# A change to a kernel

A Trainium2 kernel in Tile. Each change is traced through the code before it is run; then its result is given, and at the end why.

## The inputs

From the reference program:

~~~python
D_MODEL = 2048
BATCH = 1
SEQ = 512
DEPTH = 1
CONV_WIDTH = D_MODEL // 2
CONV_KERNEL = 31
POOL_WIDTH = D_MODEL // 2
POOL_WINDOWS = (2, 4, 8, 16)
N_POOL_GROUPS = len(POOL_WINDOWS)
POOL_GROUP = POOL_WIDTH // N_POOL_GROUPS
POOL_OUT_GROUP = D_MODEL // N_POOL_GROUPS
MAX_WINDOW = max(POOL_WINDOWS)
N_BRANCHES = 2
IN_COLS = 2 * CONV_WIDTH + POOL_WIDTH + N_BRANCHES * D_MODEL
FFN_HIDDEN = int(math.ceil(8 * D_MODEL / 3 / 256)) * 256
DEEPNORM_ALPHA = (2.0 * DEPTH) ** 0.25
DEEPNORM_BETA = (8.0 * DEPTH) ** -0.25
LN_EPS = 1e-5
kernel_name = "hybrid_conv_pool_gated_deepnorm"
_first_inputs = setup_inputs
_narrow_inputs = setup_inputs
_drawn_inputs = setup_inputs
def setup_inputs(seed: int = 0) -> dict:
    key = jax.random.key(seed)
    ks = jax.random.split(key, 17)
    L, D = DEPTH, D_MODEL
    f32 = jnp.float32
    nrm = lambda k, shape, s: jax.random.normal(k, shape, f32) * s
    return {
        "x": jax.random.normal(ks[0], (BATCH, SEQ, D), f32),
        "w_in": nrm(ks[1], (L, D, IN_COLS), D ** -0.5),
        "dw_kernel": nrm(ks[2], (L, CONV_KERNEL, CONV_WIDTH), CONV_KERNEL ** -0.5),
        "dw_bias": nrm(ks[3], (L, CONV_WIDTH), 0.02),
        "conv_ln_g": 1.0 + nrm(ks[4], (L, CONV_WIDTH), 0.02),
        "conv_ln_b": nrm(ks[5], (L, CONV_WIDTH), 0.02),
        "w_conv_out": nrm(ks[6], (L, CONV_WIDTH, D), CONV_WIDTH ** -0.5),
        "w_pool": nrm(ks[7], (L, N_POOL_GROUPS, POOL_GROUP, POOL_OUT_GROUP), POOL_GROUP ** -0.5),
        "pool_scale": 1.0 + nrm(ks[8], (L, D), 0.02),
        "w_out": nrm(ks[9], (L, D, D), D ** -0.5 * DEEPNORM_BETA),
        "ln1_g": 1.0 + nrm(ks[10], (L, D), 0.02),
        "ln1_b": nrm(ks[11], (L, D), 0.02),
        "w_ffn_in": nrm(ks[12], (L, D, 2 * FFN_HIDDEN), D ** -0.5),
        "w_ffn_out": nrm(ks[13], (L, FFN_HIDDEN, D), FFN_HIDDEN ** -0.5 * DEEPNORM_BETA),
        "ln2_g": 1.0 + nrm(ks[14], (L, D), 0.02),
        "ln2_b": nrm(ks[15], (L, D), 0.02),
    }
def setup_inputs(seed=0):
    import zlib
    import numpy as np
    out = dict(_first_inputs(seed))
    spreads = {}
    factors = {'dw_bias': 8.0,
     'conv_ln_g': 8.0,
     'conv_ln_b': 8.0,
     'pool_scale': 8.0,
     'ln1_g': 2.75,
     'ln1_b': 2.788,
     'ln2_g': 2.782,
     'ln2_b': 2.75}
    for name, (base, spread) in spreads.items():
        noise = np.random.default_rng([zlib.crc32(name.encode()), seed]).standard_normal(out[name].shape)
        drawn = base * np.exp(spread * noise) if base else spread * noise
        out[name] = __import__('jax').numpy.asarray(drawn.astype(out[name].dtype))
    for name, factor in factors.items():
        out[name] = (out[name] * factor).astype(out[name].dtype)
    return out
def setup_inputs(seed=0):
    out = dict(_narrow_inputs(seed))
    wider = {'conv_ln_g': 4.59, 'conv_ln_b': 4.26, 'pool_scale': 3.69, 'ln2_g': 3.12, 'ln2_b': 3.13}
    for name, times in wider.items():
        mean = out[name].mean()
        out[name] = (mean + times * (out[name] - mean)).astype(out[name].dtype)
    return out
def setup_inputs(seed=0):
    import zlib
    import numpy as np
    out = dict(_drawn_inputs(seed))
    spreads = {}
    factors = {}
    for name, (base, spread) in spreads.items():
        noise = np.random.default_rng([zlib.crc32(name.encode()), seed]).standard_normal(out[name].shape)
        drawn = base * np.exp(spread * noise) if base else spread * noise
        out[name] = __import__('jax').numpy.asarray(drawn.astype(out[name].dtype))
    for name, factor in factors.items():
        out[name] = (out[name] * factor).astype(out[name].dtype)
    return out
~~~

## The kernel

This version passes the check below. Parts that the changes do not touch are left out, as marked.

~~~python
from contextlib import ExitStack
import numpy as np
import concourse.bass as bass
import concourse.tile as tile
from concourse import mybir
from concourse._compat import with_exitstack
from concourse.masks import make_identity
F32 = mybir.dt.float32
F32R = mybir.dt.float32r
I32 = mybir.dt.int32
AF = mybir.ActivationFunctionType
ALU = mybir.AluOpType
PSUM = bass.MemoryType.PSUM
DRAM = bass.MemoryType.DRAM
P = 128
D = 2048
S = 512
H = S // 2
CW = 1024
TAPS = 31
HID = 5632
WINDOWS = (2, 4, 8, 16)
ALPHA = 2.0 ** 0.25
EPS = 1e-5
KT = D // P
# ... lines 26 to 33 stand in the diff
C_DWB = C_DW + 8 * TAPS
C_CG = C_DWB + 8
C_CB = C_CG + 8
C_PS = C_CB + 8
C_G1 = C_PS + 16
C_B1 = C_G1 + 16
# ... lines 40 to 49 stand in the diff
    pp = ctx.enter_context(tc.tile_pool(name="ps", bufs=8, space=PSUM))
    def pair(dt=F32, shape=(2, 512)):
# ... lines 52 to 57 stand in the diff
    make_identity(nc, ident)
    pr = const.tile([P, C_END], F32, name="pr")
    def col(c):
        return pr[:, c:c + 1]
    def f32(t):
        return t.bitcast(F32)
# ... lines 64 to 74 stand in the diff
    def stretch(ap, *lead):
        at = len(blocks)
        blocks.extend(ap[lead + (g,)] for g in range(ap.shape[len(lead)]))
        return at
    use = {}
    for g in range(4):
        use["glu", g] = stretch(w1, g)
    for g in range(PLAIN):
        use["gate", g] = stretch(w1, 4 + g)
    strassen = []
    strassen_order = [8, 9] + list(range(PLAIN, 8))
    for i, g in enumerate(strassen_order):
        use["gate", g] = stretch(wgs, i)
    strassen.append(range(use["gate", strassen_order[0]], len(blocks)))
    for g in range(4):
        use["yc", g] = stretch(wconv, g)
        use["yp", g] = stretch(wpool, g)
    for c in range(2):
        use["out", c] = stretch(wout, c)
# ... lines 94 to 105 stand in the diff
            use["fo", r, c] = len(blocks)
            blocks.extend(wfo[c, g] for g in range(g0, g0 + n))
        g0 += n
    def in_strassen(n):
        return any(n in r for r in strassen)
# ... lines 111 to 175 stand in the diff
    def spread(items, n):
        return [items[i * len(items) // n:(i + 1) * len(items) // n] for i in range(n)]
    def channel_major(at, n_blocks, hi, lo, ps=None, half=None, during=()):
        ps = ps or [bank() for _ in range(4)]
        sl = slice(0, 512) if half is None else slice(H * half, H * half + H)
        during = spread(during, n_blocks)
        for g in range(n_blocks):
            for f in during[g]:
                f()
            wh, wl = weights(at + g)
            for k in range(2):
                kt = 2 * g + k
                for c in range(4):
                    cs = slice(c * P, (c + 1) * P)
                    first = g == 0 and k == 0
                    last = g == n_blocks - 1 and k == 1
                    o = ps[c][:, sl]
                    nc.tensor.matmul(o, lhsT=wh[:, k, cs], rhs=hi[kt], start=first, stop=False)
                    nc.tensor.matmul(o, lhsT=wh[:, k, cs], rhs=lo[kt], start=False, stop=False)
                    nc.tensor.matmul(o, lhsT=wl[:, k, cs], rhs=hi[kt], start=False, stop=last)
        return ps
    def position_major(at, n_blocks, hi, lo, tbs, during=()):
        ps = {t: bank() for t in tbs}
        during = spread(during, n_blocks)
        for g in range(n_blocks):
            for f in during[g]:
                f()
            wh, wl = weights(at + g)
            for k in range(2):
                kt = 2 * g + k
                for t in tbs:
                    ts = slice(t * P, (t + 1) * P)
                    first = g == 0 and k == 0
                    last = g == n_blocks - 1 and k == 1
                    nc.tensor.matmul(ps[t], lhsT=hi[kt][:, ts], rhs=wh[:, k, :], start=first, stop=False)
                    nc.tensor.matmul(ps[t], lhsT=hi[kt][:, ts], rhs=wl[:, k, :], start=False, stop=False)
                    nc.tensor.matmul(ps[t], lhsT=lo[kt][:, ts], rhs=wh[:, k, :], start=False, stop=last)
        return ps
    def mean_rstd(stats):
        mv = small.tile([P, 2], F32, name="mv")
        nc.vector.bn_aggr(mv, stats)
        v = small.tile([P, 1], F32, name="v")
        nc.vector.tensor_scalar(v, mv[:, 1:2], EPS, None, op0=ALU.add)
        i = small.tile([P, 1], I32, name="i")
        nc.vector.tensor_scalar(i, v.bitcast(I32), 1, None, op0=ALU.logical_shift_right)
        vs = small.tile([P, 3], F32, name="vs")
        for k, f in enumerate((64.0, 16.0, 4.0)):
            nc.vector.tensor_scalar(vs[:, k:k + 1], v, f, None, op0=ALU.mult)
        y = small.tile([P, 1], F32, name="y")
        nc.vector.tensor_scalar(y.bitcast(I32), i, -1.0, float(0x5F3759DF - (3 << 23) - (1 << 31)),
                                op0=ALU.mult, op1=ALU.add)
        for k in range(3):
            t = small.tile([P, 1], F32, name="t")
            nc.vector.scalar_tensor_tensor(t, y, vs[:, k:k + 1], y, op0=ALU.mult, op1=ALU.mult)
            y2 = small.tile([P, 1], F32, name="y")
            nc.vector.scalar_tensor_tensor(y2, t, -3.0, y, op0=ALU.add, op1=ALU.mult)
# ... lines 232 to 234 left out
    def load_x(g):
        t = pair()
        for k in (0, 1) if g == 0 else (slice(0, 2),):
            nc.scalar.dma_start(t[:, k], xT[:, 2 * g:2 * g + 2][:, k])
        x_raw.append(t)
    def split_x(g):
        if g == 5:
            nc.scalar.dma_start(pr, prm)
        while len(x_raw) < min(KT // 2, g + 3):
            load_x(len(x_raw))
        h, l = pair(F32R), pair(F32R)
        for k in (0, 1) if g == 0 else (slice(0, 2),):
            if g == 0:
                nc.vector.tensor_copy(h[:, k], x_raw[g][:, k])
            else:
                nc.scalar.copy(h[:, k], x_raw[g][:, k])
            nc.vector.tensor_tensor(l[:, k], x_raw[g][:, k], f32(h[:, k]), op=ALU.subtract)
        xh.extend(halves([h]))
        xl.extend(halves([l]))
    def conv_taps(u, c):
# ... lines 255 to 257 left out
        def tap(s):
            nc.vector.scalar_tensor_tensor(acc[:, s:], u[:, :S - s], col(C_DW + c * TAPS + TAPS - 1 - s),
                                           acc[:, s:], op0=ALU.mult, op1=ALU.add)
        background.append(first)
        for s in range(1, TAPS):
            background.append(lambda s=s: tap(s))
# ... lines 264 to 270 left out
    for g in range(4):
        ps = channel_major(use["glu", g], 8, xh, xl, during=[lambda i=i: split_x(i) for i in range(8)] if g == 0 else ())
        u, acc = pair(), pair()
        for i in range(2):
            sg = unit()
            nc.scalar.activation(sg, ps[2 + i], AF.Sigmoid)
            nc.vector.tensor_tensor(u[:, i], ps[i], sg, op=ALU.mult)
            conv_taps((u[:, i], acc[:, i]), 2 * g + i)
        conv.extend(halves([acc]))
    gates = [[dram.tile([P, 2, 512], F32, name=f"gate{g}_{i}") for i in range(2)] for g in range(10)]
    acts = [dram.tile([P, 2, 512], F32, name=f"conv{i}") for i in range(4)]
    def take(t):
        r = pair()
# ... lines 284 to 286 left out
    def pool_pair(i):
# ... lines 288 to 292 left out
        def double():
            s, q, u = state
            n = pair()
            nc.vector.tensor_tensor(n[:, :, q:], s[:, :, q:], s[:, :, :S - q], op=ALU.add)
            nc.vector.tensor_copy(n[:, :, :q], s[:, :, :q])
            state[:] = n, 2 * q, u
        def finish():
            s, _, u = state
            for k in range(2):
                nc.vector.tensor_tensor(s[:, k, :w - 1], s[:, k, :w - 1],
                                        pr[:, C_RC + 16 * i:C_RC + 16 * i + w - 1], op=ALU.mult)
            nc.vector.scalar_tensor_tensor(s, s, 1.0 / w, u, op0=ALU.mult, op1=ALU.subtract)
            pooled[i] = [halves([t]) for t in split(s)]
        return [start] + [double] * (w.bit_length() - 1) + [finish]
    normed = {}
    def norm_conv(t):
        ts = slice(t * P, (t + 1) * P)
        b2 = [bank(), bank()]
        st = small.tile([P, 2, 6], F32, name="cst")
        for h in range(2):
            for c in range(4):
                nc.tensor.transpose(b2[h][:, c * P:(c + 1) * P], conv[4 * h + c][:, ts], ident)
            nc.vector.bn_stats(st[:, h, :], b2[h])
        mu, rs = mean_rstd(st)
        nm = small.tile([P, 1], F32, name="nm")
        nc.vector.scalar_tensor_tensor(nm, mu, -1.0, rs, op0=ALU.mult, op1=ALU.mult)
        for h in range(2):
            if t % 2 == 0:
                normed[t // 2, h] = pair()
            nc.scalar.activation(normed[t // 2, h][:, t % 2], b2[h], AF.Identity, bias=nm, scale=rs)
    def swish(c):
        s = pair()
        for i in range(2):
            b = bank()
            ks = slice((2 * c + i) % 4 * P, (2 * c + i) % 4 * P + P)
            for t in range(TB):
                nc.tensor.transpose(b[:, t * P:(t + 1) * P], normed[t // 2, c // 2][:, t % 2, ks], ident)
            nc.scalar.activation(s[:, i], b, AF.Silu, bias=col(C_CB + 2 * c + i), scale=col(C_CG + 2 * c + i))
        nc.gpsimd.dma_start(acts[c], s)
    sums_x, raw_x = {}, {}
    def load_sum_x(i):
        if i not in raw_x:
            raw_x[i] = pair(), pair()
            for j, r in zip((i, i + 4), raw_x[i]):
                nc.scalar.dma_start(r, xT[:, 2 * j:2 * j + 2])
    def sum_x(i):
        load_sum_x(i)
        r1, r2 = raw_x.pop(i)
        a11, a21, a12, a22 = (r[:, :, H * h:H * h + H] for r in (r1, r2) for h in range(2))
        for o, a, b, op in ((a22, a21, a22, ALU.add), (a21, a11, a21, ALU.subtract),
                            (a11, a22, a11, ALU.subtract), (a12, a12, a11, ALU.subtract)):
            nc.vector.tensor_tensor(o, a, b, op=op)
        sums_x[i] = split(r1), split(r2)
    def operand_x(n, g, j):
        if n in (1, 2, 4):
            kt, at = 2 * g + j + (0 if n == 1 else 8), (H if n == 4 else 0)
            return (t[kt][:, at:at + H] for t in (xh, xl))
        r, at = {6: (0, 0), 7: (0, H), 3: (1, 0), 5: (1, H)}[n]
        return (t[:, j, at:at + H] for t in sums_x[g][r])
    def products(ns, w, g, ps, operand):
        for n in ns:
            wh, wl = w[n]
            for j in range(2):
                h, l = operand(n, g, j)
                for p in range(2):
                    cs = slice(p * P, (p + 1) * P)
                    o = ps[n][:, p * H:(p + 1) * H]
                    first, last = g == 0 and j == 0 and p == 0, g == 3 and j == 1 and p == 1
# ... lines 361 to 368 stand in the diff
        lambda: (norm_conv(2), norm_conv(3), load_sum_x(0)),
        lambda: (swish(0), swish(1), load_sum_x(1)), lambda: (swish(2), swish(3), sum_x(0)),
        lambda: (load_sum_x(2), sum_x(1)), lambda: (load_sum_x(3), sum_x(2)), lambda: sum_x(3), lambda: None]
    for g in range(PLAIN):
        pg = channel_major(use["gate", g], 8, xh, xl, during=during[g])
        for i in range(2):
            m = pair()
            for k in range(2):
                nc.scalar.activation(m[:, k], pg[2 * i + k], AF.Sigmoid)
            nc.gpsimd.dma_start(gates[g][i], m)
    taken = {}
    def strassen_gates(s, during=()):
        ns = (1, 2, 6, 7, 3, 5, 4)
        ps = {n: bank() for n in ns}
        during = spread(during, 4)
        for g in range(4):
            for f in during[g]:
                f()
            products(ns, weights(use["gate", s] + g), g, ps, operand_x)
        a, b, c11, c12 = (unit() for _ in range(4))
        nc.scalar.copy(a, ps[1])
        add(c11, ps[2], a)
        add(a, ps[6], a)
        add(b, ps[7], a)
        add(c12, ps[3], a)
        add(c12, ps[5], c12)
        add(a, ps[5], b)
        add(b, ps[4], b)
        for t, i, h in ((c11, 0, 0), (c12, 1, 0), (a, 1, 1), (b, 0, 1)):
            if s < 8:
                nc.scalar.activation(t, t, AF.Sigmoid)
            nc.gpsimd.dma_start(gates[s][i][:, :, h * H:h * H + H], t.rearrange("p (k s) -> p k s", k=2))
    def take_gate(g):
        taken["gate", g] = [take(gates[g][i]) for i in range(2)]
    ah, al = [], []
    def take_act_conv(c):
        taken["conv", c] = take(acts[c])
    def split_act_conv(c):
        h, l = split(taken["conv", c])
        ah.extend(halves([h]))
        al.extend(halves([l]))
    last = (lambda: None, lambda: take_act_conv(0), lambda: (split_act_conv(0), take_act_conv(1)),
            lambda: (split_act_conv(1), take_act_conv(2)))
    for s in strassen_order:
        strassen_gates(s, last if s == strassen_order[-1] else ())
    mh, ml = [], []
    for g in range(4):
        during = [lambda: take_gate(g), lambda: None, lambda: take_gate(4 + g), lambda: None]
        if g == 0:
            during[:2] = lambda: (split_act_conv(2), take_act_conv(3)), lambda: (split_act_conv(3), take_gate(g))
        pools = spread(pool_pair(g), 3) + [[]]
        during = [lambda d=d, fs=fs: [f() for f in [d] + fs] for d, fs in zip(during, pools)]
        pc = channel_major(use["yc", g], 4, ah, al, during=during)
        for c, m in enumerate(halves(taken["gate", g])):
            nc.vector.tensor_tensor(m, pc[c], m, op=ALU.mult)
        py = channel_major(use["yp", g], 1, *pooled[g])
        for c, m in enumerate(halves(taken["gate", 4 + g])):
            nc.vector.scalar_tensor_tensor(m, py[c], col(C_PS + 4 * g + c), m, op0=ALU.mult, op1=ALU.mult)
        for m, mc in zip(taken["gate", 4 + g], taken["gate", g]):
            nc.vector.tensor_tensor(m, m, mc, op=ALU.add)
            h, l = split(m)
            mh.extend(halves([h]))
            ml.extend(halves([l]))
    hp = {}
    kept = [[dram.tile([P, 2, 512], F32, name=f"kept{t}_{i}") for i in range(2)] for t in range(TB)]
    st1 = [const.tile([P, NCH, 6], F32, name=f"st1_{t}") for t in range(TB)]
    def load_residual(i):
        for t in range(TB):
            r = pair()
            nc.scalar.dma_start(r, x[t * P:(t + 1) * P, i * 1024:(i + 1) * 1024].rearrange("p (c n) -> p c n", c=2))
            hp[t, 2 * i], hp[t, 2 * i + 1] = halves([r])
            hp[t, "pair", i] = r
    def residual(t, c, ps):
        nc.vector.scalar_tensor_tensor(hp[t, c], hp[t, c], ALPHA, ps, op0=ALU.mult, op1=ALU.add)
        nc.vector.bn_stats(st1[t][:, c, :], hp[t, c])
    af, ahi, alo = {}, {}, {}
    def norm1(t):
        mr = []
        half, at = t // 2, t % 2 * P
        def stats():
            mr.extend(mean_rstd(st1[t]))
        def chunk(c):
            nc.vector.tensor_scalar(hp[t, c], hp[t, c], mr[0], mr[1], op0=ALU.subtract, op1=ALU.mult)
            b = bank()
            for k in range(4):
                ks = slice(k * P, (k + 1) * P)
                nc.tensor.transpose(b[:, ks], hp[t, c][:, ks], ident)
            parts = half == 0 or c > 1
            if t % 2 == 0:
                af[half, c] = pair(shape=(4, H))
                if parts:
                    ahi[half, c], alo[half, c] = pair(F32R, (4, H)), pair(F32R, (4, H))
            h4 = af[half, c][:, :, at:at + P]
            if c % 2:
                for k in range(4):
                    kt = 4 * c + k
                    nc.scalar.activation(h4[:, k], b[:, k * P:(k + 1) * P], AF.Identity,
                                         bias=col(C_B1 + kt), scale=col(C_G1 + kt))
            else:
                g, beta = (pr[:, a + 4 * c:a + 4 * c + 4].unsqueeze(2).broadcast_to([P, 4, P]) for a in (C_G1, C_B1))
                nc.vector.tensor_tensor(h4, b.rearrange("p (k s) -> p k s", k=4), g, op=ALU.mult)
                nc.vector.tensor_tensor(h4, h4, beta, op=ALU.add)
            if parts:
                hi, lo = (a[half, c][:, :, at:at + P] for a in (ahi, alo))
                nc.scalar.copy(hi, h4)
                nc.gpsimd.tensor_tensor(lo, h4, f32(hi), op=ALU.subtract)
            if c % 2:
                nc.gpsimd.dma_start(kept[t][c // 2], hp[t, "pair", c // 2])
        return [stats] + [lambda c=c: chunk(c) for c in range(NCH)]
    load_residual(0)
    for c in range(2):
        ps = position_major(use["out", c], 8, mh, ml, range(TB))
        if c == 0:
            load_residual(1)
        for t in range(TB):
            residual(t, c, ps[t])
    for i in range(2):
        for c in (2, 3):
            ps = position_major(use["out", c, i], 8, mh, ml, (2 * i, 2 * i + 1), during=norm1(c - 2) if i else ())
            for t in (2 * i, 2 * i + 1):
                residual(t, c, ps[t])
    spilled = [dram.tile([P, 2, 512], F32, name=f"act{s}") for s in range(NSUB)]
# ... lines 491 to 551 stand in the diff
            return
        t = pair()
        nc.sync.dma_start(t, spilled[s])
        act[s] = t
    def split_act(s):
# ... lines 557 to 564 stand in the diff
        for k in range(2):
            nc.sync.dma_start(t[:, k], rows[i, 2 * c + k].broadcast_to([P, 512]))
        return t
    g1, b1 = {}, {}
    def restore(t, i):
        if i not in g1:
            g1[i], b1[i] = row(0, i), row(1, i)
        r = pair()
        nc.sync.dma_start(r, kept[t][i])
        nc.vector.tensor_tensor(r, r, g1[i], op=ALU.mult)
        nc.vector.tensor_tensor(r, r, b1[i], op=ALU.add)
        h = hp[t, "pair", i]
        nc.vector.scalar_tensor_tensor(h, r, ALPHA, h, op0=ALU.mult, op1=ALU.add)
    def accumulate(r, t, c, ps):
        if r == 0:
            if c % 2 == 0:
                hp[t, "pair", c // 2] = pair()
                hp[t, c], hp[t, c + 1] = halves([hp[t, "pair", c // 2]])
            nc.scalar.copy(hp[t, c], ps)
        else:
            nc.vector.tensor_tensor(hp[t, c], hp[t, c], ps, op=ALU.add)
        if r == len(FO_RUNS) - 1:
            nc.vector.bn_stats(st2[t][:, c, :], hp[t, c])
    def norm2(t):
        mr = []
        def stats():
            mu, rs = mean_rstd(st2[t])
            nm = small.tile([P, 1], F32, name="nm")
            if t == TB - 1:
                nc.vector.tensor_scalar(nm, mu, -1.0, None, op0=ALU.mult)
            else:
                nc.vector.scalar_tensor_tensor(nm, mu, -1.0, rs, op0=ALU.mult, op1=ALU.mult)
            mr.extend((mu, rs, nm))
        def chunk(c):
            mu, rs, nm = mr
            z = hp[t, c]
            g, b = g2[c // 2][:, c % 2], b2[c // 2][:, c % 2]
            if t == TB - 1 or t == TB - 2 and c > 1:
                if t == TB - 1 and c > 1:
                    nc.scalar.activation(z, z, AF.Identity, bias=nm)
                    nc.gpsimd.tensor_tensor(z, z, g, op=ALU.mult)
                else:
                    nc.vector.scalar_tensor_tensor(z, z, mu, g, op0=ALU.subtract, op1=ALU.mult)
                nc.vector.scalar_tensor_tensor(z, z, rs, b, op0=ALU.mult, op1=ALU.add)
            else:
                nc.scalar.activation(z, z, AF.Identity, bias=nm, scale=rs)
                nc.gpsimd.tensor_tensor(z, z, g, op=ALU.mult)
# ... lines 612 to 623 stand in the diff
                during = [lambda s=s: split_act(s) for s in (nxt[m:] if c == NCH - 1 else nxt[:m])]
            elif r in (1, 2):
                during = [lambda t=t, c=c: restore(t, r - 1) for t in (2 * c, 2 * c + 1)]
            ps = {t: bank() for t in range(TB)}
            steps = spread(during, n)
            for g in range(n):
                for f in steps[g]:
                    f()
                wh, wl = weights(use["fo", r, c] + g)
                hi, lo = act[g0 + g]
                for k in range(2):
                    for t in range(TB):
                        ts = slice(t * P, (t + 1) * P)
                        first, last = g == 0 and k == 0, g == n - 1 and k == 1
                        nc.tensor.matmul(ps[t], lhsT=hi[k][:, ts], rhs=wh[:, k, :], start=first, stop=False)
                        nc.tensor.matmul(ps[t], lhsT=hi[k][:, ts], rhs=wl[:, k, :], start=False, stop=False)
                        nc.tensor.matmul(ps[t], lhsT=lo[k][:, ts], rhs=wh[:, k, :], start=False, stop=last)
            for t in range(TB):
                accumulate(r, t, c, ps[t])
        g0 += n
        if r == len(FO_RUNS) - 3:
            g2, b2 = ([row(i, k) for k in range(2)] for i in (2, 3))
    r = len(FO_RUNS) - 1
    w = {}
    due = [()] * NCH
    for t in range(TB):
        ts = slice(t * P, (t + 1) * P)
        for c in range(NCH):
            b = bank()
            for g in range(FO_RUNS[r]):
                if (c, g) not in w:
                    w[c, g] = weights(use["fo", r, c] + g)
                wh, wl = w[c, g]
                hi, lo = act[g0 + g]
                for k in range(2):
                    first, last = g == 0 and k == 0, g == FO_RUNS[r] - 1 and k == 1
                    nc.tensor.matmul(b, lhsT=hi[k][:, ts], rhs=wh[:, k], start=first, stop=False)
                    nc.tensor.matmul(b, lhsT=hi[k][:, ts], rhs=wl[:, k], start=False, stop=False)
                    nc.tensor.matmul(b, lhsT=lo[k][:, ts], rhs=wh[:, k], start=False, stop=last)
            accumulate(r, t, c, b)
            for f in due[c]:
                f()
        due = spread(norm2(t), NCH)
    for fs in due:
        for f in fs:
            f()
def _granules(w, cols):
    k = w.shape[0]
    w = w.reshape(k // 256, 2, P, w.shape[1])
    return np.stack([w[..., c].transpose(0, 2, 1, 3) for c in cols])
# ... lines 674 to 679 stand in the diff
           ln1_g, ln1_b, w_ffn_in, w_ffn_out, ln2_g, ln2_b):
    import concourse.bacc as bacc
    from concourse.bass_utils import run_bass_kernel_spmd
    x2 = np.asarray(x)[0]
    r = lambda at, n: np.arange(at, at + n)
    runs = lambda at, n: [r(at + 512 * i, 512) for i in range(n)]
    pairs = lambda at, n, shift: [np.concatenate((r(at + 256 * i, 256), r(at + shift + 256 * i, 256))) for i in range(n)]
    gate_runs = runs(3 * CW, 8)
    prm = np.zeros((P, C_END), np.float32)
    prm[:, C_DW:C_DWB] = np.asarray(dw_kernel)[0].T.reshape(8, P, TAPS).transpose(1, 0, 2).reshape(P, 8 * TAPS)
    for at, v in ((C_DWB, dw_bias), (C_CG, conv_ln_g), (C_CB, conv_ln_b), (C_PS, pool_scale),
                  (C_G1, ln1_g), (C_B1, ln1_b)):
        v = _by_tile(np.asarray(v)[0])
        prm[:, at:at + v.shape[1]] = v
    for i, w in enumerate(WINDOWS):
        prm[:, C_RC + 16 * i:C_RC + 16 * i + w - 1] = w / np.arange(1, w, dtype=np.float32)
    arrays = {
        "xT": x2.T.reshape(KT, P, S).transpose(1, 0, 2),
        "x": x2,
        "w1": _granules(np.asarray(w_in)[0], pairs(0, 4, CW) + gate_runs[:PLAIN]),
        "wgs": np.concatenate([_strassen_granules(np.asarray(w_in)[0][:, c].reshape(D, 2, 1, 256)) for c in runs(2 * CW, 2) + gate_runs[PLAIN:]]),
# ... lines 701 to 707 stand in the diff
    }
    arrays = {n: np.ascontiguousarray(a) for n, a in arrays.items()}
    nc = bacc.Bacc("TRN2", target_bir_lowering=False, num_devices=1)
    args = {n: nc.dram_tensor(n, a.shape, mybir.dt.from_np(a.dtype), kind="ExternalInput").ap()
            for n, a in arrays.items()}
    out = nc.dram_tensor("out", (S, D), F32, kind="ExternalOutput").ap()
    with tile.TileContext(nc) as tc:
        block_kernel(tc, out=out, **args)
    r = run_bass_kernel_spmd(nc, [arrays], core_ids=[0])
    return r.results[0]["out"].reshape(1, S, D)
~~~

## The check

Each version is built for the chip and then run in the instruction-level simulator with its race detector on. The run must end, and the outputs must be finite and agree with the reference within bounds. A version can fail by a data race, a semaphore race, a deadlock, NaN or inf, wrong values, a read of memory that it has not written, or a refusal by the build. The simulator fills memory that was never written with NaN and refuses most reads of bytes that still belong to an earlier tile. Tile gives a tile its slot at its first write; tiles of one tag take their slots in the order in which the code first writes them, while other ready work may be reordered; a deadlock over slots is found when the kernel is built.

## Change 1, to the kernel above

~~~diff
--- before.py
+++ after.py
@@ -26,8 +26,10 @@
 TB = S // P
 NCH = D // 512
 NSUB = HID // 256
+NG = HID // 512
+KH = KT // 2
 FO_RUNS = (5, 5, 5, 5, 2)
-EARLY = 3
+EARLY = 2
 PLAIN = 3
 TAPS_AHEAD = 6
 C_DW = 0
@@ -40,10 +42,10 @@
 C_RC = C_B1 + 16
 C_END = C_RC + 4 * 16
 @with_exitstack
-def block_kernel(ctx, tc, xT, x, w1, wgs, wpool, wconv, wout, wfs, wfo, prm, rows, out):
+def block_kernel(ctx, tc, xT, x, w1, wgs, wpool, wconv, wout, wfq, wfo, prm, rows, out):
     nc = tc.nc
     const = ctx.enter_context(tc.tile_pool(name="const", bufs=1))
-    dp = ctx.enter_context(tc.tile_pool(name="pairs", bufs=46))
+    dp = ctx.enter_context(tc.tile_pool(name="pairs", bufs=34))
     up = ctx.enter_context(tc.tile_pool(name="units", bufs=10))
     small = ctx.enter_context(tc.tile_pool(name="small", bufs=3))
     dram = ctx.enter_context(tc.tile_pool(name="dram", bufs=1, space=DRAM))
@@ -52,6 +54,19 @@
         return dp.tile([P, *shape], dt, tag="d", name="d")
     def unit(dt=F32, shape=(512,)):
         return up.tile([P, *shape], dt, tag="u", name="u")
+    weight_pool = ExitStack()
+    wp = [weight_pool.enter_context(tc.tile_pool(name="weights", bufs=12)), None]
+    ctx.enter_context(weight_pool)
+    def weight_pair(dt=F32, shape=(2, 512)):
+        if wp[1] is not None:
+            return quad(dt, shape)
+        return wp[0].tile([P, *shape], dt, tag="w", name="w")
+    def quad(dt=F32, shape=(4, 512)):
+        return wp[1].tile([P, *shape], dt, tag="q", name="q")
+    def to_quads():
+        if wp[1] is None:
+            weight_pool.close()
+            wp[1] = weight_pool.enter_context(tc.tile_pool(name="quads", bufs=6))
     def bank():
         return pp.tile([P, 512], F32, tag="ps", name="ps")
     ident = const.tile([P, P], F32, name="ident")
@@ -64,11 +79,16 @@
     def split_into(hi, lo, src, engine=None):
         nc.scalar.copy(hi, src)
         (engine or nc.vector).tensor_tensor(lo, src, f32(hi), op=ALU.subtract)
-    def split(src, engine=None):
+    def split(src, engine=None, new=None):
         shape = src.shape[1:]
-        hi, lo = pair(F32R, shape), pair(F32R, shape)
+        new = new or pair
+        hi, lo = new(F32R, shape), new(F32R, shape)
         split_into(hi, lo, src, engine)
         return hi, lo
+    def split_one(src):
+        q = quad(F32R, (2, *src.shape[1:]))
+        split_into(q[:, 0], q[:, 1], src)
+        return q[:, 0], q[:, 1]
     def halves(ts):
         return [t[:, i, :] for t in ts for i in range(2)]
     blocks = []
@@ -94,12 +114,21 @@
     for i in range(2):
         for c in (2, 3):
             use["out", c, i] = stretch(wout, c)
-    for s in range(EARLY):
-        use["fe", s] = len(blocks)
-        blocks.extend(wfs[s, g, 0] for g in range(4))
-    for s in range(NSUB):
-        use["fs", s] = stretch(wfs, s)
-    strassen.append(range(use["fs", 0], len(blocks)))
+    kinds = {}
+    def stage(kind, g):
+        use[kind, g] = len(blocks)
+        if kind == "3":
+            new = [wfq[g, k:k + 2, :, 1].rearrange("k p n -> p k n") for k in range(0, KH, 2)]
+        else:
+            new = [wfq[g, k, :, {"early": 2, "plain": 1, "sums": 0}[kind]:] for k in range(KH)]
+        kinds.update((len(blocks) + i, kind) for i in range(len(new)))
+        blocks.extend(new)
+    feed = len(blocks)
+    for g in range(EARLY):
+        stage("early", g)
+    for g in range(NG):
+        stage("3" if g < EARLY else "plain", g)
+        stage("sums", g)
     g0 = 0
     for r, n in enumerate(FO_RUNS):
         for c in range(NCH):
@@ -111,65 +140,91 @@
     raw, ready = {}, {}
     AHEAD_DMA, AHEAD = 3, 2
     def load(n):
-        if n < len(blocks) and n not in raw:
-            src = blocks[n]
-            if in_strassen(n):
-                ts = [pair(shape=(2, 2, 256)) for _ in range(2)]
-                for i in range(2):
-                    nc.sync.dma_start(ts[i], src[i])
-                raw[n] = ts
+        if n >= len(blocks) or n in raw:
+            return
+        src = blocks[n]
+        if n >= feed:
+            if any(m not in ready for m in range(at_work[0], feed)):
                 return
-            t = pair(shape=src.shape[1:])
-            for k in (0, 1) if n == 0 else (slice(0, 2),):
-                nc.sync.dma_start(t[:, k], src[:, k])
-            raw[n] = t
+            to_quads()
+        if in_strassen(n):
+            ts = [weight_pair(shape=(2, 2, 256)) for _ in range(2)]
+            for i in range(2):
+                nc.sync.dma_start(ts[i], src[i])
+            raw[n] = ts
+            return
+        t = weight_pair(shape=src.shape[1:])
+        for k in (0, 1) if n == 0 else (slice(0, src.shape[1]),):
+            nc.sync.dma_start(t[:, k], src[:, k])
+        raw[n] = t
     def prepare(n):
         if n >= len(blocks) or n in ready:
             return
         load(n)
+        if n not in raw:
+            return
         t = raw[n]
         raw[n] = None
         if in_strassen(n):
-            ready[n] = combine(t, 0 <= n - use["fs", 0] < 4 * EARLY)
-            return
-        hi, lo = pair(F32R, t.shape[1:]), pair(F32R, t.shape[1:])
-        for k in range(2) if n == 0 else (slice(0, 2),):
-            split_into(hi[:, k], lo[:, k], t[:, k])
-        ready[n] = hi, lo
-    def combine(t, early):
+            ready[n] = combine(t)
+        elif kinds.get(n) == "sums":
+            ready[n] = combine_quad(t)
+        elif kinds.get(n) == "plain":
+            h, l = split(t, new=quad)
+            ready[n] = {p: (h[:, i], l[:, i]) for i, p in enumerate((3, 2, 1))}
+        elif kinds.get(n) == "early":
+            h, l = split_one(t)
+            ready[n] = {p: (h[:, i], l[:, i]) for i, p in enumerate((2, 1))}
+        elif n >= feed:
+            ready[n] = split_one(t)
+        else:
+            hi, lo = weight_pair(F32R, t.shape[1:]), weight_pair(F32R, t.shape[1:])
+            for k in range(2) if n == 0 else (slice(0, 2),):
+                split_into(hi[:, k], lo[:, k], t[:, k])
+            ready[n] = hi, lo
+    def combine(t):
         b1, b2 = t
         b11, b21, b12, b22 = b1[:, 0], b1[:, 1], b2[:, 0], b2[:, 1]
         t1, t4, t3, t2 = b11, b21, b12, unit(shape=(2, 256))
-        sub = lambda o, p, q: nc.vector.tensor_tensor(o, p, q, op=ALU.subtract)
-        if not early:
-            h1, l1 = split(b1)
+        h1, l1 = split(b1, new=weight_pair)
         sub(t1, b12, b11)
         sub(t3, b22, b12)
         sub(t2, b22, t1)
         sub(t4, b21, t2)
         h2, l2 = unit(F32R, (2, 256)), unit(F32R, (2, 256))
         split_into(h2, l2, t2)
-        h3, l3 = split(b2)
-        h4, l4 = split(b1)
-        ops = {6: (h2, l2), 7: (h3[:, 0], l3[:, 0]), 3: (h3[:, 1], l3[:, 1]),
-               5: (h4[:, 0], l4[:, 0]), 4: (h4[:, 1], l4[:, 1])}
-        if not early:
-            ops.update({1: (h1[:, 0], l1[:, 0]), 2: (h1[:, 1], l1[:, 1])})
-        return ops
+        h3, l3 = split(b2, new=weight_pair)
+        h4, l4 = split(b1, new=weight_pair)
+        return {6: (h2, l2), 7: (h3[:, 0], l3[:, 0]), 3: (h3[:, 1], l3[:, 1]),
+                5: (h4[:, 0], l4[:, 0]), 4: (h4[:, 1], l4[:, 1]), 1: (h1[:, 0], l1[:, 0]), 2: (h1[:, 1], l1[:, 1])}
+    def combine_quad(t):
+        w12, w22, w21, w11 = (t[:, i] for i in range(4))
+        add(w11, w11, w12)
+        add(w12, w12, w22)
+        add(w22, w22, w11)
+        add(w21, w21, w22)
+        h, l = split(t, new=quad)
+        return {p: (h[:, i], l[:, i]) for i, p in enumerate((7, 6, 4, 5))}
+    def add(o, p, q):
+        nc.vector.tensor_tensor(o, p, q, op=ALU.add)
+    def sub(o, p, q):
+        nc.vector.tensor_tensor(o, p, q, op=ALU.subtract)
     background = []
     per_step = [TAPS_AHEAD]
+    at_work = [0]
     def weights(n):
         s = in_strassen(n)
-        ahead = 1 if s or in_strassen(n + 1) else 4 if n >= use["fo", len(FO_RUNS) - 2, NCH - 1] else AHEAD
+        at_work[0] = n
+        ahead = 1 if s or in_strassen(n + 1) or n in kinds else AHEAD
         for i in range(ahead + 1):
             prepare(n + i)
-        for i in range(ahead + 1, ahead + 1 + (1 if s else AHEAD_DMA)):
+        for i in range(ahead + 1, ahead + 1 + (1 if s else 2 if n in kinds else AHEAD_DMA)):
             load(n + i)
             if in_strassen(n + i):
                 break
         for _ in range(min(per_step[0], len(background))):
             background.pop(0)()
-        return ready.pop(n)
+        return ready[n]
     def flush():
         while background:
             background.pop(0)()
@@ -361,8 +416,6 @@
                     nc.tensor.matmul(o, lhsT=wh[:, j, cs], rhs=h, start=first, stop=False)
                     nc.tensor.matmul(o, lhsT=wh[:, j, cs], rhs=l, start=False, stop=False)
                     nc.tensor.matmul(o, lhsT=wl[:, j, cs], rhs=h, start=False, stop=last)
-    def add(o, p, q):
-        nc.vector.tensor_tensor(o, p, q, op=ALU.add)
     during = [()] * PLAIN
     during[PLAIN - 1] = [
         lambda: (flush(), norm_conv(0), norm_conv(1)),
@@ -491,61 +544,101 @@
     sums = {}
     def sum_s(i):
         a11, a12, a21, a22 = (0, i), (0, i + 2), (1, i), (1, i + 2)
-        def step(n, o, a, b, op):
-            nc.vector.tensor_tensor(af[o], af[a], af[b], op=op)
-            sums[n, i] = split(af[o], nc.gpsimd)
-        return [lambda: step(1, a22, a21, a22, ALU.add), lambda: step(3, a21, a11, a21, ALU.subtract),
-                lambda: step(2, a11, a22, a11, ALU.subtract), lambda: step(4, a12, a12, a11, ALU.subtract)]
-    def operand(n, g, j):
-        i, k = (2 * g + j) // 4, (2 * g + j) % 4
+        def step(n, o, a, b):
+            sub(af[o], af[a], af[b])
+            sums[n, i] = split(af[o])
+        return [lambda: step(5, a22, a21, a22), lambda: step(7, a21, a21, a11),
+                lambda: step(6, a11, a11, a22), lambda: step(3, a12, a12, a11)]
+    def operand(n, kk, t):
+        i, k = kk // 4, kk % 4
+        ts = slice(t * P, (t + 1) * P)
         if n in (1, 2, 4):
             half, shift = {1: (0, 0), 2: (0, 2), 4: (1, 2)}[n]
             h, l = ahi[half, i + shift], alo[half, i + shift]
         else:
-            h, l = sums[{3: 4, 5: 1, 6: 2, 7: 3}[n], i]
-        return h[:, k], l[:, k]
-    def gate1(ps, a, c11):
-        nc.scalar.copy(a, ps[1])
-        add(c11, ps[2], a)
+            h, l = sums[n, i]
+        return h[:, k, ts], l[:, k, ts]
+    def quarter(ps, w, ns, kk):
+        for n in ns:
+            wh, wl = w[n]
+            for t in range(2):
+                h, l = operand(n, kk, t)
+                o = ps[n, t]
+                nc.tensor.matmul(o, lhsT=h, rhs=wh, start=kk == 0, stop=False)
+                nc.tensor.matmul(o, lhsT=h, rhs=wl, start=False, stop=False)
+                nc.tensor.matmul(o, lhsT=l, rhs=wh, start=False, stop=kk == KH - 1)
+    def run_stage(kind, g, ns, during=()):
+        ps = {(n, t): bank() for n in ns for t in range(2)}
+        during = spread(during, KH)
+        for kk in range(KH):
+            for f in during[kk]:
+                f()
+            if kind == "3":
+                h, l = weights(use[kind, g] + kk // 2)
+                w = {3: (h[:, kk % 2], l[:, kk % 2])}
+            else:
+                w = weights(use[kind, g] + kk)
+            quarter(ps, w, ns, kk)
+        return ps
+    kept_sums = {}
+    def after_first(g, ps):
+        a, c11 = [unit(), unit()], pair()
+        for t in range(2):
+            nc.scalar.copy(a[t], ps[1, t])
+            add(c11[:, t], ps[2, t], a[t])
         nc.scalar.activation(c11, c11, AF.Silu)
-    early = {}
-    def first_products(s, during):
-        ps = {n: bank() for n in (1, 2)}
-        during = spread(during, 4)
-        for g in range(4):
-            for f in during[g]:
-                f()
-            h, l = weights(use["fe", s] + g)
-            products((1, 2), {1: (h[:, 0], l[:, 0]), 2: (h[:, 1], l[:, 1])}, g, ps, operand)
-        early[s] = pair()
-        gate1(ps, early[s][:, 0], early[s][:, 1])
-    def strassen_ffn(s, during=()):
-        ns = (6, 7, 3, 5, 4) if s < EARLY else (1, 2, 6, 7, 3, 5, 4)
-        ps = {n: bank() for n in ns}
-        during = spread(during, 4)
-        for g in range(4):
-            for f in during[g]:
-                f()
-            products(ns, weights(use["fs", s] + g), g, ps, operand)
-        b, c12 = unit(), unit()
-        if s < EARLY:
-            a, c11 = early[s][:, 0], early[s][:, 1]
+        kept_sums[g] = a, c11
+    def after_third(ps):
+        p3 = [unit(), unit()]
+        for t in range(2):
+            nc.scalar.copy(p3[t], ps[3, t])
+        return p3
+    def after_sums(g, ps, p3):
+        a, c11 = kept_sums[g]
+        v7, c22 = pair(), [unit(), unit()]
+        for t in range(2):
+            sub(a[t], ps[6, t], a[t])
+            add(v7[:, t], ps[7, t], a[t])
+        for t in range(2):
+            add(c22[t], ps[5, t], v7[:, t])
+            add(a[t], ps[5, t], a[t])
+        for t in range(2):
+            sub(v7[:, t], ps[4, t], v7[:, t])
+        nc.scalar.activation(v7, v7, AF.Silu)
+        for t in range(2):
+            add(p3[t], p3[t], a[t])
+            nc.vector.tensor_tensor(c11[:, t], c11[:, t], p3[t], op=ALU.mult)
+        for t in range(2):
+            nc.vector.tensor_tensor(v7[:, t], v7[:, t], c22[t], op=ALU.mult)
+        kept_sums[g] = c11, v7
+    def turn(g, i):
+        o = pair()
+        for j in range(2):
+            b = bank()
+            ks = slice((2 * i + j) * P, (2 * i + j + 1) * P)
+            for t in range(TB):
+                nc.tensor.transpose(b[:, t * P:(t + 1) * P], kept_sums[g][t // 2][:, t % 2, ks], ident)
+            nc.scalar.copy(o[:, j], b)
+        nc.gpsimd.dma_start(spilled[2 * g + i], o)
+    early_steps = spread(norm1(2) + norm1(3) + sum_s(0) + sum_s(1), EARLY)
+    for g, fs in enumerate(early_steps):
+        after_first(g, run_stage("early", g, (1, 2), fs))
+    waiting = []
+    for g in range(NG):
+        if g < EARLY:
+            p3 = after_third(run_stage("3", g, (3,)))
         else:
-            a, c11 = unit(), unit()
-            gate1(ps, a, c11)
-        add(a, ps[6], a)
-        add(b, ps[7], a)
-        add(c12, ps[3], a)
-        add(c12, ps[5], c12)
-        nc.vector.tensor_tensor(c11, c11, c12, op=ALU.mult)
-        add(a, ps[5], b)
-        add(b, ps[4], b)
-        nc.scalar.activation(b, b, AF.Silu)
-        nc.vector.tensor_tensor(b, b, a, op=ALU.mult)
-        for i, t in enumerate((c11, b)):
-            nc.gpsimd.dma_start(spilled[s][:, :, i * H:(i + 1) * H], t.rearrange("p (k s) -> p k s", k=2))
-    for s, fs in enumerate(spread(norm1(2) + norm1(3) + sum_s(0) + sum_s(1), EARLY)):
-        first_products(s, fs)
+            fs = [lambda: None] * 8
+            slots = [4, 6] if len(waiting) == 1 else [4, 5, 6, 7]
+            for at, (w, i) in zip(slots, [(w, i) for w in waiting for i in range(2)]):
+                fs[at] = lambda w=w, i=i: turn(w, i)
+            waiting = []
+            ps = run_stage("plain", g, (1, 2, 3), fs)
+            after_first(g, ps)
+            p3 = after_third(ps)
+        ps = run_stage("sums", g, (6, 7, 5, 4))
+        after_sums(g, ps, p3)
+        waiting.append(g)
     act = {}
     def take_act(s):
         if s in act or s >= NSUB:
@@ -557,8 +650,6 @@
         take_act(s)
         h, l = split(act[s])
         act[s] = halves([h]), halves([l])
-    for s in range(NSUB):
-        strassen_ffn(s, (lambda: None, lambda: None, lambda: take_act(0), lambda: split_act(0)) if s == NSUB - 1 else ())
     st2 = [const.tile([P, NCH, 6], F32, name=f"st2_{t}") for t in range(TB)]
     def row(i, c):
         t = pair()
@@ -612,12 +703,13 @@
                 nc.gpsimd.tensor_tensor(z, z, b, op=ALU.add)
             (nc.scalar if c % 2 else nc.sync).dma_start(out[t * P:(t + 1) * P, c * 512:(c + 1) * 512], z)
         return [stats] + [lambda c=c: chunk(c) for c in range(NCH)]
+    split_act(0)
     g0 = 0
     for r, n in enumerate(FO_RUNS[:-1]):
         for c in range(NCH):
             during = []
             if c == 0 and r == 0:
-                during = [lambda s=s: split_act(s) for s in range(1, n)]
+                during = [lambda s=s: split_act(s) for s in range(1, n)] + [lambda i=i: turn(NG - 1, i) for i in range(2)]
             elif c >= NCH - 2:
                 nxt = range(g0 + n, g0 + n + FO_RUNS[r + 1])
                 m = len(nxt) // 2
@@ -674,6 +766,9 @@
 def _strassen_granules(w):
     w = w.reshape(2, 4, 2, P, *w.shape[1:])
     return w.transpose(5, 1, 4, 3, 0, 2, 6)
+def _quads(w):
+    w = w.reshape(2, KH, P, 2, -1, 512).transpose(4, 1, 2, 0, 3, 5)
+    return np.stack([w[:, :, :, k, c] for k, c in ((0, 1), (1, 1), (1, 0), (0, 0))], axis=3)
 def _by_tile(v):
     return v.reshape(-1, P).T
 def kernel(x, w_in, dw_kernel, dw_bias, conv_ln_g, conv_ln_b, w_conv_out, w_pool, pool_scale, w_out,
@@ -701,7 +796,7 @@
         "wpool": np.stack([_granules(w, runs(0, 1))[0] for w in np.asarray(w_pool)[0]]),
         "wconv": _granules(np.asarray(w_conv_out)[0], runs(0, 4)),
         "wout": _granules(np.asarray(w_out)[0], runs(0, 4)),
-        "wfs": _strassen_granules(np.asarray(w_ffn_in)[0].reshape(D, 2, NSUB, 256)),
+        "wfq": _quads(np.asarray(w_ffn_in)[0]),
         "wfo": _granules(np.asarray(w_ffn_out)[0], runs(0, 4)),
         "prm": prm,
         "rows": np.stack([np.asarray(v)[0] for v in (ln1_g, ln1_b, ln2_g, ln2_b)]).reshape(4, NCH, 1, 512),
~~~

### Trace

1. Hunks in order.
   - Constants: `NG` = 11, `KH` = 8, `EARLY` 3 to 2.
   - Signature and pools: `wfs` becomes `wfq`; `pairs` 46 to 34; new `weights` pool (tag "w", 12 slots), replaced by `quads` (tag "q", 6 slots) in `to_quads`.
   - `split` takes `new`; `split_one` puts hi and lo in one quad.
   - Block list: `stage` kinds early, 3, plain, sums; `feed` marks the first of them.
   - `load`, `prepare`, `combine`, `combine_quad`, `weights`: weight tiles move to tags "w" and "q"; the look-ahead of 4 near the last runs goes; `ready[n]` is no longer popped.
   - `add` moves up.
   - FFN: `sum_s`, `operand`, `quarter`, `run_stage`, `after_*`, `turn` replace the old products.
   - `split_act(0)` and two `turn(NG - 1, i)` move into run 0.
   - Host: `_quads` and `"wfq"`.

2. Space. Pairs were 46 × 4 KiB = 184 KiB. Now 34 × 4 = 136, plus `weights` 12 × 4 = 48, or `quads` 6 × 8 KiB = 48. The sum stays 184 KiB, so nothing grows.

3. Does tag "w" carry the gate blocks? A Strassen block holds two raws and writes h1, l1, h3, l3, h4, l4. At `weights(n)` inside the stretch, block n holds 6, block n+1's raws 2, and h1, l1, h3, l3 make 12. `b2` is last read by its split, which frees h4's slot. l4 is then the thirteenth and waits until a tile of block n is released. Those matmuls need only operands already written and their own seven banks, so they can be placed ahead of l4. A stall, with no cycle.

4. The switch. With n = feed-3, `prepare` finishes feed-3, feed-2 and feed-1, so `any(m not in ready for m in range(at_work[0], feed))` is false and `to_quads()` runs. No tag "w" tile is first written after that; the remaining "w" reads are matmuls. A release depends on all accessors, so the quads' DMAs wait for those matmuls, which wait for nothing from the quads.

5. Tag "q" in the FFN. A plain or sums block uses one raw quad and two for h and l. At `weights(n)`: h,l(n) are 2, raws n+1 and n+2 are 2, h,l(n+1) are 2, total 6. The load of n+3 then takes raw n+1's slot after the split. h,l(n-1) go once the preceding matmuls have read them. It fits exactly, and no first write depends on a later one.

6. Is the algebra right? `_quads` stacks w12, w22, w21, w11; `combine_quad` makes w11+w12 (5), w12+w22 (7), w11+w12+w22 (6) and w21 plus that (4). `sum_s` gives a21-a22 (5), a21-a11 (7), a11-a21+a22 (6), a12-a11+a21-a22 (3). For c12 = p3+P5+P6-P1 the a11 terms are -w22+(w11+w12+w22)-w11 = w12, a12 gives w22, and a21 and a22 cancel. `v7` and c22 likewise give a21·w12 among their terms. The slices `2:` and `1:` line up with the keys (2, 1) and (3, 2, 1).

7. PSUM and pairs in the FFN. `run_stage("sums", ...)` takes 8 banks; plain takes 6 and the `turn` banks follow one at a time, each freed by `nc.scalar.copy(o[:, j], b)`. Pairs: 12 in ahi/alo plus 16 in sums = 28; four kept c11/v7 tiles make 32, and one `turn` output 33. That is under 34. Units: two early pairs of `a` (4), p3 (2), c22 (2) = 8 of 10.

8. Tag "q" in the output runs but the last. A block is a raw quad plus one quad from `split_one`: (2, 2, 512) fp32 = 8 KiB, one slot. With `AHEAD` 2 and `AHEAD_DMA` 3: splits n, n+1, n+2 and raws n+3, n+4, and n+5 after raw n+2 is released: 6 slots. It closes because each split is read in one stretch of matmuls only.

9. The last run is different. `FO_RUNS[r]` = 2 and `NCH` = 4, so `w[c, g] = weights(use["fo", r, c] + g)` is filled with 8 blocks at t = 0, and each is read again at t = 1, 2 and 3 through `wh, wl = w[c, g]`. Every one is n >= feed, hence `ready[n] = split_one(t)`: 8 quads with readers at t = 3. The pool has `bufs=6`. Formerly these 16 hi/lo tiles lay in the 46 pair slots.

10. Could the first block's slot come back early by reordering t = 1..3 of c = 0? Blocks 0 to 5 cover c = 0, 1, 2 at t = 0. The seventh split, for c = 3, g = 0, can get a slot only if one of blocks 0..5 is released, and block 0 needs its matmuls at t = 3, c = 0. Those write a later `bank()`. Tiles of tag "ps" are first written in code order: the bank of (t = 0, c = 3) precedes that of (t = 1, c = 0), and its first matmul reads the seventh split. So the split waits on a release, the release on a later bank, and that bank on the split. Spare banks do not help, since the order is what blocks. Raw tiles of the same tag only tighten it: raws for blocks 6 and 7 also need "q" slots.

11. Does any line let those blocks live elsewhere? `to_quads` acts only once, `weight_pair` returns `quad(dt, shape)` ever after, and `split_one` always calls `quad`. The final loop is unchanged. No exit exists.

12. Weighing. Steps 3 to 8 leave stalls but no race, wrong value or unwritten read. Step 10 is a cycle on every schedule: 8 resident split quads against 6 slots, with PSUM order closing the loop. It will be met when the kernel is scheduled at build, before any value exists. The forecast is a deadlock over slots of tag "q" in the last output run.

Verdict before the run: it deadlocks (chance of passing: 4 in 100).

### Result

The version deadlocked.

~~~text
DeadlockException: Deadlock detected!
Tile q_16638 (needed by I-16639, InstTensorCopy from kernel.py::80) is waiting for a slot of tag 'q' (without tag= or offset=, a tile's tag is its name) of pool 'quads' (bufs=6); all of that tag's slots are held by q_16558, q_16561, q_16593, q_16596, q_16627, q_16630.
If the tiles on a line above must be live at the same time, raise bufs= for their tag or give some of them another tag.
  line 809, in kernel: with tile.TileContext(nc) as tc:
~~~

## Trying a fix

Steps 9 and 10 found this fault: the six named holders fill `bufs=6` of pool 'quads', and q_16638, written by I-16639, is a split waiting there. With the final loop as it is, a repair must house eight resident splits; the 34 pair slots have room in the last run, the quads have not.

~~~diff
--- before.py
+++ after.py
@@ -177,5 +177,5 @@
             ready[n] = {p: (h[:, i], l[:, i]) for i, p in enumerate((2, 1))}
         elif n >= feed:
-            ready[n] = split_one(t)
+            ready[n] = split(t) if n >= use["fo", len(FO_RUNS) - 1, 0] else split_one(t)
         else:
             hi, lo = weight_pair(F32R, t.shape[1:]), weight_pair(F32R, t.shape[1:])
~~~

The last run's splits leave tag "q", so only short-lived raws remain there. Tag "d" then holds 8 `hp` tiles, 4 of `g2` and `b2`, 4 of `act` and 16 weight tiles: 32 of 34. At the end of run 3 the count is about 8 + 4 + 14 + 4, plus a raw. Older `act` tiles have readers earlier in the code, so waits on them resolve. The chief risk is a value or ordering fault that the deadlock hid. Chance of passing: 84 in 100.

The patched version passed the check.

The run confirms that all eight resident splits fit in pair slots and that no second fault hid behind the deadlock; the patched version was not run on a chip. The patch cures the fault. It gives up quads for the last run's splits and leaves 2 of 34 pair slots spare in the counted steady state.

## Why change 1 failed

The rule is that first writes of one tag come in code order, as the check states: a split in tag "q" cannot step past the bank order that holds back the last readers of the earlier blocks.

The squeeze comes sooner than step 10 has it. `weights` of the last run's first block leaves blocks 0 to 2 split and raws 3 to 5 loaded, which fills `bufs=6`. `weights` of block 1 then splits block 3, a seventh tile, and raw 3 is free only after that split. Blocks 0 to 2 are read up to `t` = 3, through banks first written after the bank of `t` = 0, `c` = 2, whose first matmul needs block 4's split, later still in tag "q".

Before the change these hi/lo tiles lay in the 46 pair slots.

On a chip. The build stops while the instructions are being ordered, so no program exists and nothing reaches a chip.

The trace in hindsight. Steps 9 and 10 decided it: blocks kept for all four `t` in quads, closed into a cycle by PSUM order.

Step 10 is false in "The seventh split, for c = 3, g = 0": the fourth split of the run, `c` = 1, `g` = 1, already stalls. Its premise that the splits of blocks 0 to 5 are all placed first is false likewise; only those of blocks 0, 1 and 2 are. Step 12's 8 against 6 is a true total, but 3 splits plus 3 raws block first.

Two smaller statements are false and do not touch the verdict. Step 6 says that "`v7` and c22 likewise give a21·w12 among their terms": only c22 does, since `v7` ends as P4-P7-P6+P1, which is a21·w11 + a22·w21. Step 1 says that `split_act(0)` moves into run 0: it stands before `g0 = 0`, outside the loop, and only the two `turn(NG - 1, i)` calls are in run 0.

That steps 3 to 8 hide no deadlock is borne out by the patched version, which keeps those lines and passes.

To carry over. When a change moves operands to a smaller tag, count the slots in each loop that keeps them across an outer pass, and add the raw tiles already loaded ahead under that tag.
